# A change to a kernel

A Trainium2 kernel in Tile. Each change is traced through the code before it is run; then its result is given, and at the end why.

## The inputs

From the reference program:

~~~python
D_MODEL = 2048
BATCH = 1
SEQ = 256
DEPTH = 1
N_Q_HEADS = 16
N_KV_HEADS = 4
Q_GROUP = N_Q_HEADS // N_KV_HEADS
HEAD_DIM = 128
WINDOW = 128
BLOCK = 128
ATTN_WIDTH = N_Q_HEADS * HEAD_DIM
KV_WIDTH = N_KV_HEADS * HEAD_DIM
SSM_WIDTH = D_MODEL // 2
SSM_GROUP = 16
SSM_GROUPS = SSM_WIDTH // SSM_GROUP
SSM_STATE = 64
DT_MIN = 1e-3
DT_MAX = 1e-1
PEER_HEADS = 8
N_KEYS = 128
N_EXPERTS = N_KEYS * N_KEYS
PEER_QDIM = 256
PEER_HALF = PEER_QDIM // 2
PEER_TOPK = 16
PEER_TOKEN_BLOCK = 128
RMS_EPS = 1e-6
IN_WIDTH = ATTN_WIDTH + 2 * KV_WIDTH + SSM_WIDTH + 2 * D_MODEL
IN_SPLITS = (ATTN_WIDTH, ATTN_WIDTH + KV_WIDTH, ATTN_WIDTH + 2 * KV_WIDTH,
             ATTN_WIDTH + 2 * KV_WIDTH + SSM_WIDTH,
             ATTN_WIDTH + 2 * KV_WIDTH + SSM_WIDTH + D_MODEL)
DEPTH_2 = 2
N_MIXERS = 2
N_LAYERS_A = (DEPTH_2 + 1) // 2
N_LAYERS_B = DEPTH_2 // 2
DSA_PATTERNS = ((128, 1), (512, 4), (2048, 16))
DSA_GROUPS = len(DSA_PATTERNS)
DSA_HEADS = 16
DSA_HEAD_DIM = 128
def setup_inputs(seed=0):
    out = dict(first_inputs(seed))
    for name, value in second_inputs(seed + 1).items():
        if name != "x":
            out[name + "_2"] = value
    return out
def setup_inputs(seed=0):
    import zlib
    import numpy as np
    out = dict(_drawn_inputs(seed))
    spreads = {}
    factors = {'mix_norm_g': 4.53,
     'q_norm_g': 8.0,
     'k_norm_g': 8.0,
     'attn_sink': 5.259,
     'ssm_a_re': 8.0,
     'ssm_b_re': 3.217,
     'ssm_b_im': 3.179,
     'ssm_c_re': 3.21,
     'ssm_c_im': 3.207,
     'ffn_norm_g': 3.057,
     'mla_q_norm_2': 8.0,
     'mla_kv_norm_2': 8.0,
     'ln_g_2': 3.99,
     'ln_b_2': 3.876}
    for name, (base, spread) in spreads.items():
        noise = np.random.default_rng([zlib.crc32(name.encode()), seed]).standard_normal(out[name].shape)
        drawn = base * np.exp(spread * noise) if base else spread * noise
        out[name] = __import__('jax').numpy.asarray(drawn.astype(out[name].dtype))
    for name, factor in factors.items():
        out[name] = (out[name] * factor).astype(out[name].dtype)
    return out
~~~

## The kernel

This version passes the check below. Parts that the changes do not touch are left out, as marked.

~~~python
import math
from contextlib import ExitStack, contextmanager
import numpy as np
import concourse.bass as bass
import concourse.tile as tile
from concourse import mybir
from concourse.masks import make_identity
F32 = mybir.dt.float32
BF16 = mybir.dt.bfloat16
F32R = mybir.dt.float32r
I32 = mybir.dt.int32
U32 = mybir.dt.uint32
# ... lines 13 to 17 left out
P = 128
S = 256
D = 2048
NT = 2
KB = D // P
HEADS = 16
MAGIC = 12582912.0
NEG = 1.0e30
AHEAD = 3000
# ... lines 27 to 33 stand in the diff
    a = np.float32(v)
    c1 = (a.view(np.uint32) & np.uint32(0xFFFFF000)).view(np.float32)
    b = np.float32(v - float(c1))
    c2 = (b.view(np.uint32) & np.uint32(0xFFFFF000)).view(np.float32)
    c3 = np.float32(v - float(c1) - float(c2))
    return float(c1), float(c2), float(c3)
class ActT:
    def __init__(self, hi, lo, per=8):
        self.h, self.l, self.per = hi, lo, per
# ... lines 43 to 46 left out
    def fetch(self, n):
        while self.coming and self.done < n:
            if next(self.coming, self) is self:
                self.coming = None
            self.done += 2
    def hi(self, kb):
        return self.h[kb // self.per][:, kb % self.per, :]
    def lo(self, kb):
        return self.l[kb // self.per][:, kb % self.per, :]
def later(gen, n):
    for _ in range(n):
        yield
    yield from gen
class Lane:
    def __init__(self, rate):
        self.rate, self.credit, self.work = rate, 0.0, []
    def add(self, gen):
        self.work.append(gen)
# ... lines 65 to 76 left out
    def drain(self, left=0):
        while len(self.work) > left:
            self.step()
class Kernel:
    def __init__(self, ctx, tc, a, out):
        self.tc, self.nc, self.a, self.out = tc, tc.nc, a, out
        ep = lambda **k: ctx.enter_context(tc.tile_pool(**k))
        self.cp = ep(name="const", bufs=1)
        self.up = ep(name="units", bufs=15)
        self.wp = ep(name="wts", bufs=3)
        self.tp = ep(name="tmp", bufs=2)
        self.pa = ep(name="acc", bufs=4, space=PSUM)
        self.px = ep(name="aux", bufs=4, space=PSUM)
        self.dp = ep(name="scratch", bufs=1, space=DRAM)
        self.lanes, self.pool_lo = [], False
        self.consts()
    def lane(self, rate):
        q = Lane(rate)
        self.lanes.append(q)
        return q
# ... lines 97 to 99 left out
    def u8(self, name, shape=(P, 2048), dt=F32):
        return self.up.tile(list(shape), dt, tag="u8", name=name)
    def t4(self, name, shape=(P, 1024), dt=F32):
        return self.tp.tile(list(shape), dt, tag="t4", name=name, bufs=4)
    def t2(self, name, shape=(P, 512), dt=F32):
        return self.tp.tile(list(shape), dt, tag="t2", name=name, bufs=7)
    def t1(self, name, shape=(P, 256), dt=F32):
        return self.tp.tile(list(shape), dt, tag="t1", name=name, bufs=8)
    def t0(self, name, shape=(P, 64), dt=F32):
        return self.tp.tile(list(shape), dt, tag="t0", name=name, bufs=12)
    def tiny(self, name, shape):
        return self.tp.tile(list(shape), F32, tag="tiny", name=name, bufs=8)
    def acc(self, name="acc"):
        return self.pa.tile([P, 512], F32, tag="acc", name=name)
    def aux(self, name="aux"):
        return self.px.tile([P, 512], F32, tag="aux", name=name)
    @contextmanager
    def phase(self, name):
        with self.tc.tile_pool(name=name, bufs=1, reuse_waits="tile") as p:
            keep, self.cp = self.cp, p
            yield
            self.cp = keep
    def consts(self):
        nc, cp = self.nc, self.cp
        self.ident = cp.tile([P, P], F32, name="ident")
        make_identity(nc, self.ident)
        self.half_pi = cp.tile([P, 1], F32, name="half_pi")
# ... lines 127 to 131 left out
        with self.tc.high_priority(offset=AHEAD):
            self.nc.sync.dma_start(out=out, in_=in_)
    def copy(self, out, in_):
        self.nc.scalar.activation(out, in_, AF.Copy)
    def rsqrt(self, var, n, eps):
# ... lines 137 to 146 left out
        for k in range(3):
            src = i.bitcast(F32) if k == 0 else r
            nc.vector.scalar_tensor_tensor(q, src, -0.5, src, ALU.mult, ALU.mult)
            nc.vector.tensor_tensor(q, q, v, ALU.mult)
            nc.vector.scalar_tensor_tensor(r, q, 1.5, src, ALU.add, ALU.mult)
# ... lines 152 to 154 left out
        for tt in range(NT):
# ... lines 156 to 163 left out
    def row_stats(self, name):
        return [self.t0(name, (P, 4, 6)) for _ in range(NT)]
    def act_t(self, nk, name):
        nt = -(-nk // 8)
        k = min(nk, 8)
        hi = [self.u8(f"{name}_h{i}", (P, k, S), F32R) for i in range(nt)]
        lo = [self.u8(f"{name}_l{i}", (P, k, S), F32R) for i in range(nt)]
        return ActT(hi, lo)
    def transpose_in(self, dst, src, kbs, scale=None):
        nc = self.nc
        for k0 in kbs[::2]:
            ps = self.aux("tr")
            for j in range(2):
                for tt in range(NT):
                    o = (j * NT + tt) * P
                    nc.tensor.transpose(ps[:, o:o + P], src(tt, k0 + j), self.ident)
            if scale is None:
                pv = ps.rearrange("p (k t) -> p k t", k=2)
                i, r = divmod(k0, dst.per)
                h = dst.h[i][:, r:r + 2, :]
                self.copy(h, pv)
                nc.vector.tensor_tensor(dst.l[i][:, r:r + 2, :], pv, h.bitcast(F32), ALU.subtract)
            else:
                for j in range(2):
                    pj = ps[:, j * S:(j + 1) * S]
                    g = scale[:, k0 + j:k0 + j + 1]
                    h = dst.hi(k0 + j)
                    nc.scalar.activation(h, pj, AF.Copy, scale=g)
                    nc.vector.scalar_tensor_tensor(dst.lo(k0 + j), pj, g, h.bitcast(F32),
                                                   ALU.mult, ALU.subtract)
            yield
    def columns(self, vec, n, name, fold=False):
        nc = self.nc
        rows = self.t2(name + "_r", (n, P))
        if fold:
            self.load(rows.rearrange("k (a i) -> k a i", a=4), vec.rearrange("(a k i) -> k a i", a=4, i=32))
        else:
            self.load(rows, vec.rearrange("(k p) -> k p", p=P))
        ps = self.aux("col")
        nc.tensor.transpose(ps[:, :n], rows, self.ident[:n, :n])
# ... lines 204 to 210 stand in the diff
            if fold:
                for k in range(nk):
                    nc.sync.dma_start(out=raw[:, k], in_=w.rearrange("(a k i) n -> a k i n", a=4, i=32)[
                        :, k0 + k, :, c0:c0 + n])
            else:
                nc.sync.dma_start(out=raw, in_=w[k0 * P:(k0 + nk) * P, c0:c0 + n].rearrange(
# ... lines 217 to 245 stand in the diff
        c1, c2, c3 = _split3(k / (2.0 * math.pi))
        hr = self.t0("tn_h", (P, n), F32R)
        nc.vector.tensor_copy(hr, th)
        h = hr.bitcast(F32)
        l = self.t0("tn_l", (P, n))
        nc.vector.tensor_tensor(l, th, h, ALU.subtract)
        p = self.t0("tn_p", (P, n))
        nc.vector.tensor_scalar(p, h, c1, None, ALU.mult)
        q = self.t0("tn_q", (P, n))
        nc.vector.tensor_scalar(q, p, MAGIC, MAGIC, ALU.add, ALU.subtract)
        nc.vector.tensor_tensor(p, p, q, ALU.subtract)
# ... lines 257 to 262 left out
    def wrap(self, f, tmp):
        nc = self.nc
        nc.vector.tensor_scalar(tmp, f, MAGIC, MAGIC, ALU.add, ALU.subtract)
        nc.vector.tensor_tensor(f, f, tmp, ALU.subtract)
# ... lines 267 to 271 left out
    def exp_small(self, out, x, n):
# ... lines 273 to 277 left out
        nc.vector.tensor_scalar(k, k, MAGIC, None, ALU.subtract)
# ... lines 279 to 299 left out
    def rms_t(self, xs, st, g, name, ahead=0, fold=False):
        nc = self.nc
        h = self.act_t(KB, name)
        def make():
            with self.tc.high_priority(offset=ahead):
                r = self.rms(st)
            for c in range(4):
                xn = []
                with self.tc.high_priority(offset=ahead):
                    for tt in range(NT):
                        t = self.t2(f"{name}_n")
                        tv, xv = t, xs[tt][:, c * 512:(c + 1) * 512]
                        if fold:
# ... lines 313 to 315 left out
                        xn.append(t)
                steps = self.transpose_in(h, lambda tt, kb: xn[tt][:, (kb % 4) * P:(kb % 4 + 1) * P],
                                          range(4 * c, 4 * c + 4), g)
                for _ in range(2):
                    with self.tc.high_priority(offset=ahead):
                        next(steps)
# ... lines 322 to 348 left out
    def ssm_params(self):
        nc, a = self.nc, self.a
        N = 64
        slots = self.u8("sp", (P, 32, N))
# ... lines 353 to 361 left out
        ps = self.aux("sp")
# ... lines 363 to 421 left out
        for k in ("b_re", "b_im", "c_re", "c_im"):
            raw = self.u8("raw_" + k, (N, 2048))
# ... lines 424 to 435 left out
        for k in ("b_re", "b_im", "c_re", "c_im"):
            v = raws[k]
            if k[2] == "r":
                pair = self.u8("par_" + k[0], (P, 2, N, 16))
            dst = pair[:, 0 if k[2] == "r" else 1]
# ... lines 441 to 449 left out
    def ssm_tables(self):
# ... lines 451 to 456 left out
        for q0 in range(0, 64, 8):
# ... lines 458 to 465 left out
            sc = self.t4("ph_sc", (P, 8, 2, 64))
# ... lines 467 to 518 left out
    def ssm_states(self, fb, d, wT, sc):
# ... lines 520 to 557 left out
        lo = 0 if d else 1
# ... lines 559 to 581 left out
        self.CX, self.S = [], []
# ... lines 583 to 592 left out
        for k0 in range(0, 8, 2):
# ... lines 594 to 608 left out
    def ssm_run(self):
        nc, uT = self.nc, self.uT
        q3 = (P, 4, 2, 64)
        for fb in range(8):
# ... lines 613 to 618 left out
            kT = []
# ... lines 620 to 638 left out
            for d in range(2):
                sc = self.t2("ph", q3)
# ... lines 641 to 672 left out
        for tt in range(NT):
# ... lines 674 to 678 left out
        for tt in range(NT):
# ... lines 680 to 683 left out
    def heads_t(self, src, out, scale=None):
        nc = self.nc
        for h0 in range(0, 4, 2):
            ps = self.aux("htr")
            for j in range(2):
                for tt in range(NT):
                    o = (j * NT + tt) * P
                    nc.tensor.transpose(ps[:, o:o + P], src(tt, h0 + j), self.ident)
            pv = ps.rearrange("p (h t) -> p h t", h=2)
            if scale is None:
                self.copy(out[:, h0:h0 + 2, :], pv)
            else:
                nc.scalar.activation(out[:, h0:h0 + 2, :], pv, AF.Copy, scale=scale)
            yield
# ... lines 698 to 707 left out
    def block1_consts(self):
        nc, a, cp = self.nc, self.a, self.cp
# ... lines 710 to 721 left out
    def attention1(self, g, q, kT, v, o):
        nc = self.nc
        qT = self.t4("qT", (P, 4, S))
# ... lines 725 to 727 left out
        for tt in range(NT):
# ... lines 729 to 755 left out
        for tt, (s, inv) in enumerate(rows):
# ... lines 757 to 769 left out
    def block1(self):
# ... lines 771 to 774 left out
        hT = self.rms_t(xs, st, g, "hT", 2 * AHEAD)
# ... lines 776 to 779 left out
        att = self.lane(1.0)
        ssm.add(self.ssm_params())
        ssm.add(self.ssm_tables())
        self.pool_lo = True
# ... lines 784 to 790 left out
        kv = self.u8("kv", (P, 2, 4, S))
        kT, v = kv[:, 0], kv[:, 1].rearrange("p a b -> p (a b)").rearrange("p (t c) -> p t c", t=2)
        ps = self.dense(hT, KB, w, 2048, 512)
        k = self.head_rms(ps, "k")
        att.add(later(self.heads_t(lambda tt, h: k[:, tt, h * P:(h + 1) * P], kT, self.gk), 2))
        ps = self.dense(hT, KB, w, 2560, 512)
        for tt in range(NT):
# ... lines 798 to 800 left out
        def gate(i, c):
            ps = self.dense(hT, KB, w, 4096 + 2048 * i + c * 512, 512)
            t = self.t4("gate", (P, 2, 512))
            for tt in range(NT):
                self.copy(t[:, tt], ps[tt])
            nc.sync.dma_start(out=gates[i, :, c], in_=t)
        def gate_in(i, c):
            t = self.t4("gate_in", (P, 2, 512))
# ... lines 809 to 811 left out
        self.pool_lo = False
        ssm.drain()
# ... lines 814 to 817 left out
        for c in range(8):
            if c < 4:
                if c % 2 == 0:
                    ou = self.u8(f"o{c}", (P, 2, 2, 512))
                ps = self.dense(hT, KB, w, c * 512, 512)
                os_.append(ou[:, c % 2])
                att.add(self.attention1(c, self.head_rms(ps, "q"), kT, v, os_[c]))
            else:
                gate(1, c - 4)
        att.drain()
        for c in range(4):
            gate(0, c)
        ssm.drain()
# ... lines 831 to 833 left out
        for c in range(4):
# ... lines 835 to 838 left out
            pa = self.dense(yT, 8, a["glu_w_a"][0], c * 512, 512)
            pb = self.dense(yT, 8, a["glu_w_b"][0], c * 512, 512)
            for tt in range(NT):
                sb = self.t2("glu_b")
# ... lines 843 to 845 left out
            merged.append(m)
        oT = self.act_t(KB, "oT")
        oT.come(self.transpose_in(oT, lambda tt, kb: os_[kb // 4][:, tt, (kb % 4) * P:(kb % 4 + 1) * P], range(KB)))
        for c in range(4):
            gt = gate_in(0, c)
            ps = self.dense(oT, KB, a["w_attn_o"][0], c * 512, 512)
            for tt in range(NT):
                t = self.t2("ya")
                nc.vector.tensor_tensor(t, ps[tt], gt[:, tt], ALU.mult)
                nc.vector.tensor_tensor(merged[c][:, tt], merged[c][:, tt], t, ALU.add)
        mT = self.act_t(KB, "mT")
        mT.come(self.transpose_in(mT, lambda tt, kb: merged[kb // 4][:, tt, (kb % 4) * P:(kb % 4 + 1) * P],
                                  range(KB)))
        xs = self.load_x()
        return xs, self.add_out(mT, a["w_out"][0], xs)
    def top16(self, v, idx, s, n, name):
        nc = self.nc
        r = self.t1(name + "_rest", (P, n))
# ... lines 864 to 868 left out
    def peer_keys(self):
        nc, a = self.nc, self.a
        kT = self.u8("keysT", (P, 4, 512))
        for c in range(4):
            keys = self.t2("keys", (P, 2, 2, P))
            for f in range(2):
                self.load(keys[:, :, f, :], a[f"peer_sub_keys_{f + 1}"][0, 2 * c:2 * c + 2].rearrange("h k d -> k h d"))
            kp = self.aux("keysT")
            for h in range(2):
                for f in range(2):
                    nc.tensor.transpose(kp[:, (2 * h + f) * P:(2 * h + f + 1) * P], keys[:, h, f, :], self.ident)
            self.copy(kT[:, c], kp)
# ... lines 881 to 895 stand in the diff
            for j in range(4):
                nc.tensor.matmul(sp[:, j * P:(j + 1) * P], lhsT=qT[:, j, tt * P:(tt + 1) * P],
                                 rhs=kT[:, j * P:(j + 1) * P], start=True, stop=True)
            sc = self.t2("psc_s")
            self.copy(sc, sp)
            for h in range(2):
                v = self.t0("pv", (P, 2, 16))
                ix = self.t0("pix", (P, 2, 16), U32)
                for f in range(2):
                    self.top16(v[:, f], ix[:, f], sc[:, (2 * h + f) * P:(2 * h + f + 1) * P], P, "k")
                hh = 2 * c + h
                nc.vector.tensor_copy(R["keys"][:, tt, :, hh, :], ix)
                cand = self.t1("cand", (P, 16, 16))
                nc.vector.tensor_tensor(cand, v[:, 0, :, None].to_broadcast([P, 16, 16]),
                                        v[:, 1, None, :].to_broadcast([P, 16, 16]), ALU.add)
                self.top16(R["top"][:, tt, hh, :], R["pos"][:, tt, hh, :], cand.rearrange("p a b -> p (a b)"), 256, "c")
            yield
    def peer_select(self):
        nc, R = self.nc, self.route
        top = R["top"].rearrange("p t h k -> p (t h) k")
        e = self.t1("gate_e", (P, 16, 16))
        nc.vector.tensor_tensor(e, top, top[:, :, 0:1].to_broadcast([P, 16, 16]), ALU.subtract)
# ... lines 918 to 921 left out
        nc.vector.tensor_tensor(e, e, den[:, :, None].to_broadcast([P, 16, 16]), ALU.mult)
        pos = R["pos"].rearrange("p t h k -> p (t h k)")
        cols = [None, None, e.rearrange("p a b -> p (a b)")]
        for f in range(2):
            b = self.t1("pos_b", (P, 256), U32)
# ... lines 927 to 930 left out
            bf = self.t1("pos_f", (P, 2, 8, 16))
            nc.vector.tensor_copy(bf.rearrange("p t h k -> p (t h k)"), b)
            sel = self.t1(f"sel{f}", (P, 2, P))
            for tt in range(NT):
                eq = self.u8("pick_eq", (P, 8, 16, 16))
                nc.vector.tensor_tensor(eq, bf[:, tt, :, :, None].to_broadcast([P, 8, 16, 16]),
                                        self.ramp128[:, None, None, 0:16].to_broadcast([P, 8, 16, 16]), ALU.is_equal)
                nc.vector.tensor_tensor(eq, eq, R["keys"][:, tt, f, :, None, :].to_broadcast([P, 8, 16, 16]), ALU.mult)
                nc.vector.tensor_reduce(sel[:, tt], eq.rearrange("p h k a -> p (h k) a"), axis=AX.X, op=ALU.add)
            cols[f] = sel.rearrange("p t c -> p (t c)")
        self.route["cols"] = cols
    def peer_picks(self):
        nc, cols = self.nc, self.route["cols"]
        picks = self.cp.tile([P, 3, S], F32, name="picks")
        for k in range(3):
            ps = self.aux("pickT")
            for tt in range(NT):
                nc.tensor.transpose(ps[:, tt * P:(tt + 1) * P], cols[k][:, tt * P:(tt + 1) * P], self.ident)
            self.copy(picks[:, k], ps[:, :S])
        return picks
    def peer_route(self):
        for _ in range(N1):
            yield
        self.peer_select()
        for _ in range(N2):
            yield
        yield from self.peer_gates(self.peer_picks())
    def peer_gates(self, picks):
        nc = self.nc
        def prepare(n):
            o = self.t2("onehot", (P, 2, 2, P))
# ... lines 962 to 968 left out
        for n in range(S // 2):
# ... lines 970 to 972 left out
            ps = self.aux("gates")
# ... lines 974 to 976 left out
            self.copy(st[:, :, t0:t0 + 2].rearrange("p j t -> p t j"), ps[:, :S].rearrange("p (t j) -> p t j", t=2))
# ... lines 978 to 981 left out
    def down_rows(self, j, hf, pool):
        nc = self.nc
        w = self.a["peer_down"][0]
        src = bass.AP(tensor=w.tensor, offset=w.offset + j * D + hf * 256, ap=[[512, 4], [P * D, P], [1, 256]])
        with self.tc.high_priority(offset=AHEAD):
            raw = self.wp.tile([P, 1024], F32, tag="raw", name="rawd")
# ... lines 988 to 991 left out
            wh = self.wp.tile([P, 8, P], F32R, tag="wh", name="dh")
            wl = self.wp.tile([P, 8, P], F32R, tag="wl", name="dl")
# ... lines 994 to 1000 left out
    def peer_down(self, half, hT):
# ... lines 1002 to 1004 left out
        with self.tc.manual_schedule(engines={nc.tensor.engine}):
            for n, (j, hf) in enumerate(units):
                wh, wl = self.down_rows(half * 64 + j, hf, POOL[half](n))
# ... lines 1008 to 1013 left out
                for b in range(8):
                    kb = hf * 8 + b
# ... lines 1016 to 1024 left out
    def peer_up(self, half, A, xs):
        nc = self.nc
        rows = self.a["peer_up"][0].rearrange("(i j) d -> j i d", j=P)
        ps = [[self.acc(f"up{b}") for b in range(4)], [self.aux(f"up{b}") for b in range(4)]]
        for jq in range(16):
# ... lines 1030 to 1039 left out
            for j in range(4):
                e = jq * 4 + j
                for hf in range(2):
                    with self.tc.high_priority(offset=AHEAD):
                        raw = self.wp.tile([P, 1024], F32, tag="raw", name="rawu")
                        nc.sync.dma_start(out=raw, in_=rows[half * 64 + e, :, hf * 1024:(hf + 1) * 1024])
                        wh = self.wp.tile([P, 2, 512], F32R, tag="wh", name="uh")
                        wl = self.wp.tile([P, 2, 512], F32R, tag="wl", name="ul")
                        rv = raw.rearrange("p (b n) -> p b n", b=2)
                        self.copy(wh, rv)
                        nc.vector.tensor_tensor(wl, rv, wh.bitcast(F32), ALU.subtract)
                    for tt in range(NT):
                        wt = h[:, j, tt * P:(tt + 1) * P]
                        wlo = l[:, j, tt * P:(tt + 1) * P]
                        for b in range(2):
                            o = ps[tt][hf * 2 + b]
                            nc.tensor.matmul(o, lhsT=wt, rhs=wh[:, b], start=e == 0, stop=False)
                            nc.tensor.matmul(o, lhsT=wt, rhs=wl[:, b], start=False, stop=False)
                            nc.tensor.matmul(o, lhsT=wlo, rhs=wh[:, b], start=False, stop=e == 63)
        for tt in range(NT):
# ... lines 1060 to 1062 left out
    def peer(self, xs, st):
        nc, a, cp = self.nc, self.a, self.cp
        keysT = self.peer_keys()
        self.ramp128 = cp.tile([P, P], F32, name="ramp128")
        self.iota(self.ramp128, [[1, P]])
        g = self.columns(a["ffn_norm_g"][0], KB, "g_ffn", True)
        hT = self.rms_t(xs, st, g, "h2T", 2 * AHEAD, True)
        self.route = {"keysT": keysT, "top": cp.tile([P, 2, 8, 16], F32, name="r_top"),
                      "pos": cp.tile([P, 2, 8, 16], U32, name="r_pos"),
                      "keys": cp.tile([P, 2, 2, 8, 16], F32, name="r_keys")}
        self.gscr = self.dp.tile([P, 32, 16, 64], F32, name="gate_scratch")
        best = self.lane(1.0)
        self.pool_lo = True
        for c in range(4):
            best.add(self.peer_query(c, hT))
        best.drain()
        self.pool_lo = False
        self.lanes = []
        route = self.lane(RT)
        route.add(self.peer_route())
        for half in range(2):
            A = self.peer_down(half, hT)
            route.drain()
            self.peer_up(half, A, xs)
        self.lanes = []
    def block2_consts(self):
        nc, a, cp = self.nc, self.a, self.cp
        dist = self.t2("d2", (P, NT, S), I32)
        nc.gpsimd.iota(dist, pattern=[[P, NT], [-1, S]], base=0, channel_multiplier=1)
        fd = self.t2("d2f", (P, NT, S))
        nc.vector.tensor_copy(fd, dist)
        masks = cp.tile([P, 4, 3 * P], BF16, name="masks")
        self.mask = lambda g0, g1, tt: masks[:, g0:g1, tt * P:tt * P + (tt + 1) * P]
        bad = self.t2("d2b", (P, NT, S))
        t = self.t2("d2t", (P, NT, S))
        m = self.t2("d2m", (P, NT, S), I32)
# ... lines 1099 to 1117 left out
        inv = self.t0("inv", (P, 64))
        for i, v in enumerate(_INV):
            nc.gpsimd.memset(inv[:, i:i + 1], v)
        f = self.t1("rope_f", (P, NT, 64))
        for tt in range(NT):
            ang = self.t0("ang", (P, 64))
            nc.vector.tensor_scalar(ang, inv, pf[:, tt:tt + 1], None, ALU.mult)
            p, b = self.turns(ang, 64, 1.0)
            nc.vector.tensor_tensor(f[:, tt], p, b, ALU.add)
        self.wrap(f, self.t1("rope_w", (P, NT, 64)))
        sc = self.t1("rope_s", (P, 2, NT, 64))
        self.sincos(sc[:, 0], sc[:, 1], f)
        self.rc = cp.tile([P, NT, 2, 64], F32, name="rope_c")
        self.rs = cp.tile([P, NT, 2, 64], F32, name="rope_sn")
        self.rc2 = cp.tile([P, NT, 2, 32], F32, name="rope_c2")
        self.rs2 = cp.tile([P, NT, 2, 32], F32, name="rope_sn2")
        for c, s_, v in ((self.rc, self.rs, sc), (self.rc2, self.rs2, sc[:, :, :, ::2])):
# ... lines 1135 to 1140 stand in the diff
        shape = [P, nh, 2, half]
        t = self.t2("rope_t", shape)
        o4 = out.rearrange("p h (u e) -> p h u e", u=2)
        x4 = x.rearrange("p h (u e) -> p h u e", u=2)
        nc.vector.tensor_tensor(t, x4[:, :, ::-1, :], s_[:, tt, None].to_broadcast(shape), ALU.mult)
        nc.vector.tensor_tensor(o4, x4, c[:, tt, None].to_broadcast(shape), ALU.mult)
        nc.gpsimd.tensor_tensor(o4, o4, t, ALU.add)
    def softmax_rows(self, s, nh, den):
        nc = self.nc
        m = self.t0("sm_m", (P, nh))
        nc.vector.tensor_reduce(m, s, axis=AX.X, op=ALU.max, negate=True)
# ... lines 1152 to 1168 stand in the diff
            ps = self.dense(xT, KB, w, (3 * g + 2) * 2048 + qd * 512, 512)
            for tt in range(NT):
                self.copy(vu[:, g % 2, tt], ps[tt])
            v.append(vu[:, g % 2])
        return qk, v
    def dsa_scores(self, h, tt, qk):
        nc = self.nc
        n = (tt + 1) * P
        s = self.t4("s2", (P, 1, 3 * n))
        gs = [range(3)] if tt == 0 else [range(2), range(2, 3)]
        for gr in gs:
            sp = self.aux("sc2")[:, :len(gr) * n]
            for i, g in enumerate(gr):
                nc.tensor.matmul(sp[:, i * n:(i + 1) * n], lhsT=qk[g][:, 0, h, tt * P:(tt + 1) * P],
                                 rhs=qk[g][:, 1, h, :n], start=True, stop=True)
# ... lines 1184 to 1190 left out
    def dsa_attend(self, qd, qk, v, o):
        nc = self.nc
        units = [(h, tt) for h in range(4) for tt in range(NT)]
        ahead = self.dsa_scores(*units[0], qk)
        yield
        for i, (h, tt) in enumerate(units):
            s, den = ahead
            if i + 1 < len(units):
                ahead = self.dsa_scores(*units[i + 1], qk)
                yield
            nk = 3 * (tt + 1)
            blocks = [s[:, 0, k * P:(k + 1) * P] for k in range(nk)]
            pts = []
            for k0 in range(0, nk, 4):
                ps = self.aux("ptr")
                pts += self.probs_t(blocks[k0:k0 + 4], ps)
            op = ps[:, 384:]
            yield
            self.times_v(op, pts, [v[k // (tt + 1)][:, k % (tt + 1), h * P:(h + 1) * P] for k in range(nk)])
            c0 = qd * 512 + h * P
            nc.vector.tensor_scalar(o[tt][:, c0:c0 + P], op, den, None, ALU.mult)
            yield
    def silu_gate(self, o, ps, c0, n, p0=0):
        nc = self.nc
        for tt in range(NT):
            z = ps[tt][:, p0:p0 + n]
            t = self.t2("silu", (P, n))
            nc.scalar.activation(t, z, AF.Sigmoid)
            nc.vector.tensor_tensor(t, t, z, ALU.mult)
            oc = o[tt][:, c0:c0 + n]
            nc.vector.tensor_tensor(oc, oc, t, ALU.mult)
    def out_norm(self, y, w, xs, layer, name):
        nc, a = self.nc, self.a
        yT = self.act_t(KB, name)
        yT.come(self.transpose_in(yT, lambda tt, kb: y[tt][:, kb * P:(kb + 1) * P], range(KB)))
        gb = []
        for k in ("ln_g_2", "ln_b_2"):
# ... lines 1228 to 1230 left out
            gb.append(t)
        st = self.add_out(yT, w, xs, ALPHA)
        with self.tc.high_priority(offset=2 * AHEAD):
            mv = self.stats(st)
            r = self.rsqrt(mv[:, :, 1], NT, LN_EPS)
        xT = self.act_t(KB, name + "x") if layer == 0 else None
        pieces = [(tt, xs[tt][:, c * 512:(c + 1) * 512], gb[0][:, c * 512:(c + 1) * 512], gb[1][:, c * 512:(c + 1) * 512])
                  for c in range(4) for tt in range(NT)]
        first = pieces[:2] if layer == 0 else pieces
        for tt, x, g, b in first:
            nc.vector.scalar_tensor_tensor(x, x, mv[:, tt, 0:1], g, ALU.subtract, ALU.mult)
        for n, (tt, x, g, b) in enumerate(pieces):
            rt = r[:, tt:tt + 1]
            if n >= len(first):
                e = nc.vector if tt else nc.gpsimd
                nc.vector.tensor_scalar(x, x, mv[:, tt, 0:1], rt, ALU.subtract, ALU.mult)
# ... lines 1247 to 1251 left out
            else:
                nc.vector.scalar_tensor_tensor(x, x, rt, b, ALU.mult, ALU.add)
            if layer == 1:
                nc.sync.dma_start(out=self.out[0, tt * P:(tt + 1) * P, n // 2 * 512:(n // 2 + 1) * 512], in_=x)
        if layer == 0:
            return xT.come(self.transpose_in(xT, lambda tt, kb: xs[tt][:, kb * P:(kb + 1) * P], range(KB)))
    def x_t(self, xs, name):
        xT = self.act_t(KB, name)
        return xT.come(self.transpose_in(xT, lambda tt, kb: xs[tt][:, kb * P:(kb + 1) * P], range(KB)))
# ... lines 1261 to 1271 stand in the diff
            ps = self.dense(xT, KB, self.a["dsa_w_in_2"][0], 9 * 2048 + c * 512, 512)
            self.silu_gate(o, ps, c * 512, 512)
        self.lanes = []
        return self.out_norm(o, self.a["dsa_w_out_2"][0], xs, 0, "y2T")
    def mla_latent(self, ps, gk, name):
        nc = self.nc
        g = self.columns(self.a[gk][0], 4, name + "_g")
        t = self.t4(name, (P, NT, 512))
        st = [self.t0("st_lat", (P, 1, 6)) for _ in range(NT)]
        for tt in range(NT):
            nc.vector.bn_stats(st[tt][:, 0, :], ps[tt])
        r = self.rms(st)
        for tt in range(NT):
            nc.vector.tensor_scalar(t[:, tt], ps[tt], r[:, tt:tt + 1], None, ALU.mult)
        u = self.u8(name + "T", (P, 2, 4, S), F32R)
        c = ActT([u[:, 0]], [u[:, 1]])
# ... lines 1288 to 1323 stand in the diff
            n = (tt + 1) * P
            s = self.t2("s3", (P, 2, n))
            den = self.tiny("den3", (P, 2))
            for h in range(2):
                hs = slice(h * 64, h * 64 + 64)
                ss = self.aux("sc3")[:, :n]
                nc.tensor.matmul(ss, lhsT=qT[:, h, tt * P:(tt + 1) * P], rhs=kT[:, h, :n], start=True, stop=False)
                nc.tensor.matmul(ss, lhsT=qp[hs, tt * P:(tt + 1) * P], rhs=kpT[hs, :n], start=False, stop=True)
                nc.vector.scalar_tensor_tensor(s[:, h], ss, 192.0 ** -0.5, self.mask(3, 4, tt)[:, 0], ALU.mult, ALU.add)
            self.softmax_rows(s, 2, den)
            rows.append((s, den))
        yield
        for tt, (s, den) in enumerate(rows):
            nk = tt + 1
            pts = self.probs_t([s[:, h, k * P:(k + 1) * P] for h in range(2) for k in range(nk)], self.aux("ptr"))
            yield
            op = self.aux("o3")
            for h in range(2):
                self.times_v(op[:, h * P:(h + 1) * P], pts[h * nk:(h + 1) * nk], [v[:, k, h, :] for k in range(nk)])
                cs = slice(hp * 256 + h * P, hp * 256 + (h + 1) * P)
                oh = op[:, h * P:(h + 1) * P]
                if hp < 7:
                    nc.vector.scalar_tensor_tensor(o[tt][:, cs], oh, den[:, h:h + 1], z[tt][:, cs], ALU.mult, ALU.mult)
                else:
                    nc.vector.tensor_scalar(o[tt][:, cs], oh, den[:, h:h + 1], None, ALU.mult)
    def silu(self, z, ps, c0, n, p0=0):
        nc = self.nc
        for tt in range(NT):
            x = ps[tt][:, p0:p0 + n]
            zc = z[tt][:, c0:c0 + n]
            nc.scalar.activation(zc, x, AF.Sigmoid)
            nc.vector.tensor_tensor(zc, zc, x, ALU.mult)
    def mla(self, xs, xT):
        nc, a = self.nc, self.a
        w = a["mla_w_in_2"][0]
        lat = self.lane(1.0)
        cq, t = self.mla_latent(self.dense(xT, KB, w, 0, 512), "mla_q_norm_2", "cq")
        lat.add(later(t, 2))
        ckv, t = self.mla_latent(self.dense(xT, KB, w, 512, 512), "mla_kv_norm_2", "ckv")
        lat.add(later(t, 2))
        ps = self.dense(xT, KB, w, 1024, 448)
        lat.drain()
        z = [self.u8(f"z{tt}") for tt in range(NT)]
        o = [self.u8(f"mo{tt}") for tt in range(NT)]
        kp = self.t1("kpe", (P, NT, 2, 64))
        for tt in range(NT):
            self.rope(kp[:, tt, 0:1, :], ps[tt][:, None, 0:64], tt, 1, 32)
            nc.gpsimd.tensor_copy(kp[:, tt, 1], kp[:, tt, 0])
        self.silu(z, ps, 0, 384, 64)
        kpT = self.cp.tile([P, S], F32, name="kpT")
        def turn():
            pk = self.aux("kpT")
            for tt in range(NT):
                nc.tensor.transpose(pk[:, tt * P:(tt + 1) * P], kp[:, tt].rearrange("p h e -> p (h e)"), self.ident)
            self.copy(kpT, pk[:, :S])
            yield
        lat.add(later(turn(), 2))
        att = self.lane(1.0)
        for k in ((384, 512), 0, 1, 2, (896, 512), 3, 4, (1408, 384), 5, 6, 7):
            if isinstance(k, tuple):
                c0, n = k
                self.silu(z, self.dense(xT, KB, w, 1088 + c0, n), c0, n)
            else:
                att.drain(1)
                att.add(self.mla_pair(k, cq, ckv, kpT, z, o))
        att.rate = 2.0
        ps = self.dense(xT, KB, w, 1088 + 1792, 256)
        att.drain()
# ... lines 1392 to 1394 left out
    def run(self):
# ... lines 1396 to 1399 left out
        with self.phase("block2_c"):
            self.block2_consts()
            xT = self.dsa(xs)
            self.mla(xs, xT)
def kernel(**inputs):
    import concourse.bacc as bacc
    from concourse.bass_utils import run_bass_kernel_spmd
    nc = bacc.Bacc("TRN2", target_bir_lowering=False, num_devices=1)
    arrays, args = {}, {}
    for name, v in inputs.items():
        v = np.ascontiguousarray(v)
        arrays["in_" + name] = v
        args[name] = nc.dram_tensor("in_" + name, v.shape, mybir.dt.from_np(v.dtype), kind="ExternalInput").ap()
# ... lines 1413 to 1417 left out
~~~

## The check

Each version is built for the chip and then run in the instruction-level simulator with its race detector on. The run must end, and the outputs must be finite and agree with the reference within bounds. A version can fail by a data race, a semaphore race, a deadlock, NaN or inf, wrong values, a read of memory that it has not written, or a refusal by the build. The simulator fills memory that was never written with NaN and refuses most reads of bytes that still belong to an earlier tile. Tile gives a tile its slot at its first write; tiles of one tag take their slots in the order in which the code first writes them, while other ready work may be reordered; a deadlock over slots is found when the kernel is built.

## Change 1, to the kernel above

~~~diff
--- before.py
+++ after.py
@@ -27,7 +27,7 @@
 RMS_EPS = 1e-6
 LN_EPS = 1e-5
 POOL = (lambda n: 8 if n < 40 else (5 + n % 2), lambda n: 4)
-N1, N2, RT = 24, 28, 1.5
+N1, N2, RT = 20, 32, 1.6
 ALPHA = float(np.float32(4.0 ** 0.25))
 _INV = [float(v) for v in (np.float32(1.0) / np.float32(10000.0) ** (np.arange(0, 128, 2, dtype=np.float32) / np.float32(128)))]
 def _split3(v):
@@ -204,7 +204,7 @@
         c = self.cp.tile([P, n], F32, name=name)
         nc.vector.tensor_copy(c, ps[:, :n])
         return c
-    def weights(self, w, k0, nk, c0, n, fold=False):
+    def weights(self, w, k0, nk, c0, n, fold=False, pair=0):
         nc = self.nc
         with self.tc.high_priority(offset=AHEAD):
             raw = self.wp.tile([P, nk, n], F32, tag="raw", name="raw")
@@ -217,29 +217,45 @@
                     "(k p) n -> p k n", p=P))
             wh = self.wp.tile([P, nk, n], F32R, tag="wh", name="wh")
             wl = self.wp.tile([P, nk, n], F32R, tag="wl", name="wl")
-            self.copy(wh, raw)
-            if self.pool_lo and nk == 2:
-                nc.vector.tensor_tensor(wl[:, 0], raw[:, 0], wh[:, 0].bitcast(F32), ALU.subtract)
-                nc.gpsimd.tensor_tensor(wl[:, 1], raw[:, 1], wh[:, 1].bitcast(F32), ALU.subtract)
-            else:
-                nc.vector.tensor_tensor(wl, raw, wh.bitcast(F32), ALU.subtract)
+            parts = [(raw, wh, wl)]
+            if pair:
+                two = lambda v: v.rearrange("p k (h e) -> p k h e", h=2)
+                parts = [(two(raw)[:, :, :, :pair], two(wh[:, :, :2 * pair]), two(wl[:, :, :2 * pair])),
+                         (two(raw)[:, :, :, pair:], two(wh[:, :, 2 * pair:]), two(wl[:, :, 2 * pair:]))]
+            for r, h, l in parts:
+                self.copy(h, r)
+                if self.pool_lo and nk == 2:
+                    nc.vector.tensor_tensor(l[:, 0], r[:, 0], h[:, 0].bitcast(F32), ALU.subtract)
+                    nc.gpsimd.tensor_tensor(l[:, 1], r[:, 1], h[:, 1].bitcast(F32), ALU.subtract)
+                else:
+                    nc.vector.tensor_tensor(l, r, h.bitcast(F32), ALU.subtract)
         return wh, wl
-    def dense(self, x, nk, w, c0, n, fold=False):
-        nc = self.nc
-        ps = [self.acc() for _ in range(NT)]
+    def products(self, x, nk, w, c0, n, jobs, fold=False, pair=0):
+        nc = self.nc
         for k0 in range(0, nk, 2):
             x.fetch(k0 + 6)
-            wh, wl = self.weights(w, k0, 2, c0, n, fold)
+            wh, wl = self.weights(w, k0, 2, c0, n, fold, pair)
             for j in range(2):
                 kb = k0 + j
-                for tt in range(NT):
-                    h = x.hi(kb)[:, tt * P:(tt + 1) * P]
-                    l = x.lo(kb)[:, tt * P:(tt + 1) * P]
-                    o = ps[tt][:, :n]
-                    nc.tensor.matmul(o, lhsT=h, rhs=wh[:, j], start=kb == 0, stop=False)
-                    nc.tensor.matmul(o, lhsT=h, rhs=wl[:, j], start=False, stop=False)
-                    nc.tensor.matmul(o, lhsT=l, rhs=wh[:, j], start=False, stop=kb == nk - 1)
+                first, last = kb == 0, kb == nk - 1
+                for o, tt, part in jobs:
+                    h, l = part(wh[:, j]), part(wl[:, j])
+                    if tt is None:
+                        steps = ((h, x.hi(kb)), (h, x.lo(kb)), (l, x.hi(kb)))
+                    else:
+                        xh, xl = (v[:, tt * P:(tt + 1) * P] for v in (x.hi(kb), x.lo(kb)))
+                        steps = ((xh, h), (xh, l), (xl, h))
+                    for i, (a, b) in enumerate(steps):
+                        nc.tensor.matmul(o, lhsT=a, rhs=b, start=first and i == 0, stop=last and i == 2)
             self.tick()
+    def dense(self, x, nk, w, c0, n):
+        ps = [self.acc() for _ in range(NT)]
+        self.products(x, nk, w, c0, n, [(ps[tt][:, :n], tt, lambda v: v) for tt in range(NT)])
+        return ps
+    def dense_t(self, x, nk, w, c0, fold=False):
+        ps = [self.acc().rearrange("p (h t) -> p h t", h=2) for _ in range(2)]
+        self.products(x, nk, w, c0, 512, [(ps[b // 2][:, b % 2], None, lambda v, b=b: v[:, b * P:(b + 1) * P])
+                                          for b in range(4)], fold)
         return ps
     def turns(self, th, n, k):
         nc = self.nc
@@ -881,15 +897,14 @@
         return kT
     def peer_query(self, c, hT):
         nc, a = self.nc, self.a
-        ps = self.dense(hT, KB, a["peer_w_query"][0], c * 512, 512, True)
-        q = self.t4("pq", (P, 2, 512))
-        for tt in range(NT):
-            self.copy(q[:, tt], ps[tt])
-        return self.peer_best(c, q)
-    def peer_best(self, c, q):
-        nc, a, R = self.nc, self.a, self.route
+        ps = self.dense_t(hT, KB, a["peer_w_query"][0], c * 512, True)
         qT = self.t4("pqT", (P, 4, S))
-        yield from self.heads_t(lambda tt, h: q[:, tt, h * P:(h + 1) * P], qT)
+        for b in range(2):
+            self.copy(qT[:, 2 * b:2 * b + 2], ps[b])
+        return self.peer_best(c, qT)
+    def peer_best(self, c, qT):
+        nc, R = self.nc, self.route
+        yield
         kT = R["keysT"][:, c]
         for tt in range(NT):
             sp = self.aux("psc")
@@ -1135,6 +1150,30 @@
             for u in range(2):
                 nc.vector.tensor_copy(c[:, :, u], v[:, 1])
                 nc.vector.tensor_scalar(s_[:, :, u], v[:, 0], 1.0 if u else -1.0, None, ALU.mult)
+        self.turned = {}
+        for half, c, s_ in ((64, self.rc, self.rs), (32, self.rc2, self.rs2)):
+            tabs = []
+            for v in (c, s_[:, :, ::-1]):
+                ps = self.aux("tabT")
+                for tt in range(NT):
+                    r = self.t1("tab", (P, P // (2 * half), 2, half))
+                    nc.vector.tensor_copy(r, v[:, tt, None].to_broadcast([P, P // (2 * half), 2, half]))
+                    nc.tensor.transpose(ps[:, tt * P:(tt + 1) * P], r.rearrange("p h u e -> p (h u e)"), self.ident)
+                t = cp.tile([P, S], F32, name="tabT")
+                self.copy(t, ps[:, :S])
+                tabs.append(t)
+            self.turned[half] = tabs
+    def rope_t(self, out, x, half):
+        nc = self.nc
+        c, s_ = self.turned[half]
+        n = x.shape[1]
+        t = self.t2("rope_u", (P, n, S))
+        for p0 in range(0, P, half):
+            q0 = p0 ^ half
+            nc.vector.tensor_tensor(t[p0:p0 + half], x[q0:q0 + half],
+                                    s_[q0:q0 + half, None].to_broadcast([half, n, S]), ALU.mult)
+        nc.vector.tensor_tensor(out, x, c[:, None].to_broadcast([P, n, S]), ALU.mult)
+        nc.gpsimd.tensor_tensor(out, out, t, ALU.add)
     def rope(self, out, x, tt, nh, half):
         nc = self.nc
         c, s_ = (self.rc, self.rs) if half == 64 else (self.rc2, self.rs2)
@@ -1152,17 +1191,15 @@
         for h in range(nh):
             nc.scalar.activation(s[:, h], s[:, h], AF.Exp, bias=m[:, h:h + 1], accum_out=den[:, h:h + 1])
         nc.vector.reciprocal(den, den)
-    def dsa_quad(self, qd, xT, heads):
-        nc, w = self.nc, self.a["dsa_w_in_2"][0]
+    def dsa_quad(self, qd, xT):
+        w = self.a["dsa_w_in_2"][0]
         qk, v = [], []
         for g in range(3):
             t = self.u8(f"qk{g}", (P, 2, 4, S))
             for i in range(2):
-                ps = self.dense(xT, KB, w, (3 * g + i) * 2048 + qd * 512, 512)
-                r = self.t4("roped", (P, 2, 4, P))
-                for tt in range(NT):
-                    self.rope(r[:, tt], ps[tt].rearrange("p (h e) -> p h e", h=4), tt, 4, 64)
-                heads.add(later(self.heads_t(lambda tt, h, r=r: r[:, tt, h, :], t[:, i]), 1))
+                ps = self.dense_t(xT, KB, w, (3 * g + i) * 2048 + qd * 512)
+                for b in range(2):
+                    self.rope_t(t[:, i, 2 * b:2 * b + 2], ps[b], 64)
             qk.append(t)
             if g % 2 == 0:
                 vu = self.u8(f"v{g}", (P, 2, 2, 512))
@@ -1261,11 +1298,10 @@
     def dsa(self, xs):
         xT = self.x_t(xs, "x2T")
         o = [self.u8(f"do{tt}") for tt in range(NT)]
-        heads, att = self.lane(1.0), self.lane(1.0)
+        att = self.lane(1.0)
         for qd in range(4):
-            qk, v = self.dsa_quad(qd, xT, heads)
-            heads.drain()
-            att.add(self.dsa_attend(qd, qk, v, o))
+            qk, v = self.dsa_quad(qd, xT)
+            att.add(later(self.dsa_attend(qd, qk, v, o), 1))
         for c in range(4):
             if c == 3:
                 att.drain()
@@ -1288,36 +1324,27 @@
         return c, self.transpose_in(c, lambda tt, kb: t[:, tt, kb * P:(kb + 1) * P], range(4), g)
     def mla_pair(self, hp, cq, ckv, kpT, z, o):
         nc, a = self.nc, self.a
-        psq = self.dense(cq, 4, a["mla_w_uq_2"][0], hp * 384, 384)
-        pskv = self.dense(ckv, 4, a["mla_w_ukv_2"][0], hp * 512, 512)
-        tm = self.t4("mq", (P, NT, 2, P))
-        tp = self.t1("mqp", (P, NT, 2, 64))
-        tk = self.t4("mk", (P, NT, 2, P))
+        ps = [self.acc() for _ in range(2)]
+        two = ps[0].rearrange("p (h t) -> p h t", h=2)
+        heads = lambda v: v.rearrange("p (h e) -> p h e", h=2)
+        self.products(cq, 4, a["mla_w_uq_2"][0], hp * 384, 384,
+                      [(two[:, h], None, lambda v, h=h: v[:, h * P:(h + 1) * P]) for h in range(2)]
+                      + [(ps[1][:, :S], None, lambda v: v[:, 2 * P:])], pair=P)
+        qk = self.t4("mqk", (P, 2, 2, S))
+        self.copy(qk[:, 0], two)
+        qp = self.t1("mqpT", (P, 1, S))
+        self.rope_t(qp, ps[1][:, None, :S], 32)
+        ps = [self.acc() for _ in range(2)]
+        two = ps[0].rearrange("p (h t) -> p h t", h=2)
+        self.products(ckv, 4, a["mla_w_ukv_2"][0], hp * 512, 512,
+                      [(two[:, h], None, lambda v, h=h: heads(v)[:, h, 0:P]) for h in range(2)]
+                      + [(ps[1][:, tt * S:(tt + 1) * S], tt, lambda v: heads(v)[:, :, P:2 * P]) for tt in range(NT)])
+        self.copy(qk[:, 1], two)
         v = self.t4("mv", (P, NT, 2, P))
-        for tt in range(NT):
-            qv = psq[tt][:, :384].rearrange("p (h e) -> p h e", h=2)
-            kv = pskv[tt].rearrange("p (h e) -> p h e", h=2)
-            self.copy(tm[:, tt], qv[:, :, 0:P])
-            self.rope(tp[:, tt], qv[:, :, P:192], tt, 2, 32)
-            self.copy(tk[:, tt], kv[:, :, 0:P])
-            self.copy(v[:, tt], kv[:, :, P:2 * P])
-        return self.mla_attend(hp, tm, tp, tk, v, kpT, z, o)
-    def mla_attend(self, hp, tm, tp, tk, v, kpT, z, o):
-        nc = self.nc
-        qT = self.t2("mqT", (P, 2, S))
-        kT = self.t2("mkT", (P, 2, S))
-        qp = self.t1("mqpT", (P, S))
-        for dst, src in ((qT, tm), (kT, tk)):
-            ps = self.aux("mtr")
-            for h in range(2):
-                for tt in range(NT):
-                    nc.tensor.transpose(ps[:, (h * 2 + tt) * P:(h * 2 + tt + 1) * P], src[:, tt, h, :], self.ident)
-            self.copy(dst, ps.rearrange("p (h t) -> p h t", h=2))
-            yield
-        ps = self.aux("mtr")
-        for tt in range(NT):
-            nc.tensor.transpose(ps[:, tt * P:(tt + 1) * P], tp[:, tt].rearrange("p h e -> p (h e)"), self.ident)
-        self.copy(qp, ps[:, :S])
+        self.copy(v, ps[1].rearrange("p (k h e) -> p k h e", k=NT, h=2))
+        return self.mla_attend(hp, qk[:, 0], qp[:, 0], qk[:, 1], v, kpT, z, o)
+    def mla_attend(self, hp, qT, qp, kT, v, kpT, z, o):
+        nc = self.nc
         yield
         rows = []
         for tt in range(NT):
~~~

### Trace

1. The diff in order.
 - `N1, N2, RT` becomes 20, 32, 1.6: yield counts and rate of the PEER routing lane.
 - `weights` gains `pair`: `raw`, `wh`, `wl` keep their tags and sizes, and the columns of `wh`/`wl` may be permuted.
 - `products` replaces the loop in `dense`; `dense_t` uses two `acc` banks, each viewed as `[P, 2, 256]`.
 - `peer_query` drops `pq` and its transposes and copies from PSUM to `pqT`; `peer_best` begins with a bare `yield`.
 - `block2_consts` adds `self.turned`: one `aux` bank per table, `t1` tiles named `tab`, and four tiles `cp.tile([P, S], F32, name="tabT")`.
 - `rope_t` is new: a `t2` temporary, with partition halves exchanged.
 - `dsa_quad` and `dsa` lose the `heads` lane; attention is delayed by `later(..., 1)`.
 - `mla_pair`/`mla_attend` produce transposed q and k straight from `products`, in `mqk` and `mqpT`, and v in `mv`.

2. Routing counts. `N1` and `N2` count only bare yields around `peer_select` and `peer_picks`. Their total was 52 and is 52 again. `route.drain()` comes before `peer_up`, so leftover work is still traced before its use. The counts change placement only.

3. `pair` in `weights`. For `uq`, n=384, nk=2 and pair=128. `two(raw)` is `[P,2,2,192]`, and its `:128` part goes to `wh[:, :, :256]` viewed as `[P,2,2,128]`. The remainder, 64 wide, goes to `wh[:, :, 256:]` viewed as `[P,2,2,64]`. The parts cover 256+128=384 columns, so every byte of `wh` and `wl` is written before a matmul reads it. Jobs 0 and 1 take columns 0:128 and 128:256; the third takes 256:384, which holds both heads' rotary parts. The indices close.

4. Operand shapes. In `dense_t`, lhsT is `wh[:, j][:, b*P:(b+1)*P]`, 128×128 F32R, and rhs is `x.hi(kb)`, 128×256 F32R. The result has M=128 and N=256, which is `ps[b//2][:, b%2]`. The `ckv` value jobs have lhsT 128×128 and rhs `[P,2,128]`, 256 columns, written to `ps[1][:, tt*256:(tt+1)*256]`. Each output stays inside one 2 KiB bank.

5. Do the groups of one bank disturb each other? In `dense_t` at kb=0, job b=0 issues `start=True` to columns 0:256 of bank `ps[0]`, then two accumulating matmuls. Job b=1 then issues `start=True` to columns 256:512 of the same bank on the same 128 partitions. The Trainium skill, page "PSUM — Partial Sum Buffer", states that a first matmul clears the written bits of the whole 2 KiB bank in the quadrants it writes, not only of its own columns. The bits of columns 0:256 are therefore clear when kb=1 begins. Job 0's first matmul at kb=1 has `start=False`, finds the bits clear, and overwrites the kb=0 sum. From there to kb=15 it accumulates normally. Blocks 0 and 2 thus lose rows 0 to 127 of a 2048-row contraction, while blocks 1 and 3 are whole. Two matmuls into one bank of one tile keep their traced order in the queue, and matmuls complete in issue order, so this does not depend on the schedule.

6. The same order in `mla_pair`: `two[:, 0]` and `two[:, 1]` share `ps[0]`, with nk=4, so head 0 loses one quarter of its q contraction and one quarter of its k. The value jobs tt=0 and tt=1 share `ps[1]`, so token tile 0 loses kb=0. The rotary job is alone in its bank and is whole. On a chip these are finite wrong values, also in PEER query scores that pick experts. The old `dense` gave each tt its own `acc` tile and had no second open group in a bank.

7. `rope_t` operands. For half=64, p0=0 reads x and s_ at 64:128 and writes t at 0:64; p0=64 does the reverse. For half=32 the pairs are 0/32, 32/0, 64/96 and 96/64. Both inputs of each instruction start at one partition, and all of `t` is written. The table comes from `s_[:, :, ::-1]`, so row q holds the factor belonging to row p, and the sign agrees with `rope`. GpSimd touches only `out` and `t`, both SBUF. Nothing fails here, provided the tables are live.

8. Are the tables live? `cp` is `self.cp`, the pool that `phase("block2_c")` opens with `bufs=1`. The loop runs half=64 then 32, with v = c then reversed s_. That makes four calls `t = cp.tile([P, S], F32, name="tabT")`, without a tag. A default tag comes from the name; taking it from the assigned variable `t` gives the same result, one tag for all four. Tiles of one tag share `bufs` slots, here one slot of 1 KiB per partition. All the other persistent tables printed in this function (`rope_c`, `rope_sn`, `rope_c2`, `rope_sn2`, `masks`) have names of their own.

9. Slot trace. Tile 1 (cosine, half 64) takes the slot at its first write, `self.copy(t, ps[:, :S])`. Tile 2's copy needs the slot, hence tile 1's release, which depends on every reader of tile 1. The readers are the `c[:, None]` multiplies in every `rope_t(..., 64)` of `dsa_quad`: 4 quads × 3 groups × 2 × 2 = 48 calls. The first call also multiplies by `s_`, which is tile 2, before its `acc` bank can be released.

10. Can those 48 readers finish without tile 2? Each x is an `acc` tile, and `acc` has 4 slots. The first two `dense_t` calls fill all 4, and each bank is released only after all its multiplies, two of which read tile 2. The third `dense` needs a free bank, so later readers of tile 1 never become ready. Tile 2 waits for tile 1's last reader, and that reader waits for banks held by readers of tile 2. The cycle closes, and tiles 3 and 4 stand behind it. No reordering breaks it.

11. Remaining places. `peer_best` receives `qT` already copied. In `dsa`, `later(..., 1)` delays tracing by one yield and leaves the data dependences in place. `mqk` is 2·2·256=1024 floats and fits `t4`; `mqpT` is 256 floats and fits `t1`.

12. Weighing. Two faults hold on every schedule: the single `tabT` slot for four tables that live together, and the second `start` clearing the bits of an open group. The slot cycle is met while the kernel is built, before any value is computed, so it ranks first. The forecast is a deadlock over the `tabT` slot; if the tiles somehow had separate slots, the second fault would remain.

Verdict before the run: it deadlocks (chance of passing: 3 in 100).

### Result

The version deadlocked.

~~~text
DeadlockException: Deadlock detected!
Tile tabT_24037 (needed by I-24038, InstActivation from kernel.py::135) is waiting for a slot of tag 'tabT' (without tag= or offset=, a tile's tag is its name) of pool 'block2_c' (bufs=1); all of that tag's slots are held by tabT_24028.
Tile acc_24625 (needed by I-24633, InstMatmult from kernel.py::249) is waiting for a slot of tag 'acc' (without tag= or offset=, a tile's tag is its name) of pool 'acc' (bufs=4); all of that tag's slots are held by acc_24064, acc_24065, acc_24372, acc_24373.
Tile wh_24683 (needed by I-24685, InstActivation from kernel.py::135) is waiting for a slot of tag 'wh' (without tag= or offset=, a tile's tag is its name) of pool 'wts' (bufs=3); all of that tag's slots are held by wh_24629, wh_24647, wh_24665.
Tile raw_24735 (needed by I-24736, InstDMACopy from kernel.py::216) is waiting for a slot of tag 'raw' (without tag= or offset=, a tile's tag is its name) of pool 'wts' (bufs=3); all of that tag's slots are held by raw_24681, raw_24699, raw_24717.
If the tiles on a line above must be live at the same time, raise bufs= for their tag or give some of them another tag.
  line 1441, in kernel: with tile.TileContext(nc) as tc, ExitStack() as ctx:
~~~

## Trying a fix

Steps 8 to 10 found it: tabT_24037 waits for the `bufs=1` slot of tabT_24028 in `block2_c`, while acc_24625 waits for four held banks. Each table needs its own name. Steps 5 and 6 give the second fault: one `start` per shared bank is needed.

~~~diff
--- before.py
+++ after.py
@@ -239,5 +239,5 @@
                 kb = k0 + j
                 first, last = kb == 0, kb == nk - 1
-                for o, tt, part in jobs:
+                for o, tt, part, opens in jobs:
                     h, l = part(wh[:, j]), part(wl[:, j])
                     if tt is None:
@@ -247,13 +247,13 @@
                         steps = ((xh, h), (xh, l), (xl, h))
                     for i, (a, b) in enumerate(steps):
-                        nc.tensor.matmul(o, lhsT=a, rhs=b, start=first and i == 0, stop=last and i == 2)
+                        nc.tensor.matmul(o, lhsT=a, rhs=b, start=opens and first and i == 0, stop=last and i == 2)
             self.tick()
     def dense(self, x, nk, w, c0, n):
         ps = [self.acc() for _ in range(NT)]
-        self.products(x, nk, w, c0, n, [(ps[tt][:, :n], tt, lambda v: v) for tt in range(NT)])
+        self.products(x, nk, w, c0, n, [(ps[tt][:, :n], tt, lambda v: v, True) for tt in range(NT)])
         return ps
     def dense_t(self, x, nk, w, c0, fold=False):
         ps = [self.acc().rearrange("p (h t) -> p h t", h=2) for _ in range(2)]
-        self.products(x, nk, w, c0, 512, [(ps[b // 2][:, b % 2], None, lambda v, b=b: v[:, b * P:(b + 1) * P])
+        self.products(x, nk, w, c0, 512, [(ps[b // 2][:, b % 2], None, lambda v, b=b: v[:, b * P:(b + 1) * P], b % 2 == 0)
                                           for b in range(4)], fold)
         return ps
@@ -1143,6 +1143,6 @@
         sc = self.t1("rope_s", (P, 2, NT, 64))
         self.sincos(sc[:, 0], sc[:, 1], f)
-        self.rc = cp.tile([P, NT, 2, 64], F32, name="rope_c")
-        self.rs = cp.tile([P, NT, 2, 64], F32, name="rope_sn")
+        self.rc = self.t1("rope_c", (P, NT, 2, 64))
+        self.rs = self.t1("rope_sn", (P, NT, 2, 64))
         self.rc2 = cp.tile([P, NT, 2, 32], F32, name="rope_c2")
         self.rs2 = cp.tile([P, NT, 2, 32], F32, name="rope_sn2")
@@ -1160,5 +1160,5 @@
                     nc.vector.tensor_copy(r, v[:, tt, None].to_broadcast([P, P // (2 * half), 2, half]))
                     nc.tensor.transpose(ps[:, tt * P:(tt + 1) * P], r.rearrange("p h u e -> p (h u e)"), self.ident)
-                t = cp.tile([P, S], F32, name="tabT")
+                t = cp.tile([P, S], F32, name=f"tabT{half}_{len(tabs)}")
                 self.copy(t, ps[:, :S])
                 tabs.append(t)
@@ -1329,6 +1329,6 @@
         heads = lambda v: v.rearrange("p (h e) -> p h e", h=2)
         self.products(cq, 4, a["mla_w_uq_2"][0], hp * 384, 384,
-                      [(two[:, h], None, lambda v, h=h: v[:, h * P:(h + 1) * P]) for h in range(2)]
-                      + [(ps[1][:, :S], None, lambda v: v[:, 2 * P:])], pair=P)
+                      [(two[:, h], None, lambda v, h=h: v[:, h * P:(h + 1) * P], h == 0) for h in range(2)]
+                      + [(ps[1][:, :S], None, lambda v: v[:, 2 * P:], True)], pair=P)
         qk = self.t4("mqk", (P, 2, 2, S))
         self.copy(qk[:, 0], two)
@@ -1338,6 +1338,6 @@
         two = ps[0].rearrange("p (h t) -> p h t", h=2)
         self.products(ckv, 4, a["mla_w_ukv_2"][0], hp * 512, 512,
-                      [(two[:, h], None, lambda v, h=h: heads(v)[:, h, 0:P]) for h in range(2)]
-                      + [(ps[1][:, tt * S:(tt + 1) * S], tt, lambda v: heads(v)[:, :, P:2 * P]) for tt in range(NT)])
+                      [(two[:, h], None, lambda v, h=h: heads(v)[:, h, 0:P], h == 0) for h in range(2)]
+                      + [(ps[1][:, tt * S:(tt + 1) * S], tt, lambda v: heads(v)[:, :, P:2 * P], tt == 0) for tt in range(NT)])
         self.copy(qk[:, 1], two)
         v = self.t4("mv", (P, NT, 2, P))
~~~

Four names give four slots, and the second group in a bank overwrites cleared bits instead of clearing its neighbour's. The tables add 3 KiB per partition over the failing version; the printed pools would then pass 208 KiB, so `rope_c` and `rope_sn`, now read only while tables are built, move to `t1` and return 2 KiB. Left-out constants could still overflow, and a reordered opening matmul would give wrong values; both look less likely than a pass. Chance of passing: 77 in 100.

The patched version stopped with an error in the simulator.

~~~text
RuntimeError: I-7998: start=False matmul into acc_7641 outside an open accumulation group in that PSUM bank (none started, already stopped, or the data belongs to another group): missing start=True?
~~~

### A second try, on top of the first

The build now completes, so the `tabT` deadlock and the space risk are gone; the patch for the second fault fell short. I-7998 is a `start=False` matmul into acc_7641 with no open group for its data. The first try made the second group of a shared bank begin with `start=opens and first and i == 0`, which is false there. Overwriting cleared bits is sound by the written-bits rule; the check refuses a `start=False` matmul outside an open accumulation group (none started, or already stopped), and in the first try the first group of a shared bank kept its own `stop`, which comes before the second group's last matmuls. Two groups that each open with their own `start=True` in one bank were the fault of steps 5 and 6. Both demands hold together only when each group has a bank to itself, or so it seems from this message. `dense_t` needs four banks, the `uq` products three and the `ukv` products four, and tag `acc` has four. The same sharing is mended in all three places.

~~~diff
--- before.py
+++ after.py
@@ -239,5 +239,5 @@
                 kb = k0 + j
                 first, last = kb == 0, kb == nk - 1
-                for o, tt, part, opens in jobs:
+                for o, tt, part in jobs:
                     h, l = part(wh[:, j]), part(wl[:, j])
                     if tt is None:
@@ -247,13 +247,13 @@
                         steps = ((xh, h), (xh, l), (xl, h))
                     for i, (a, b) in enumerate(steps):
-                        nc.tensor.matmul(o, lhsT=a, rhs=b, start=opens and first and i == 0, stop=last and i == 2)
+                        nc.tensor.matmul(o, lhsT=a, rhs=b, start=first and i == 0, stop=last and i == 2)
             self.tick()
     def dense(self, x, nk, w, c0, n):
         ps = [self.acc() for _ in range(NT)]
-        self.products(x, nk, w, c0, n, [(ps[tt][:, :n], tt, lambda v: v, True) for tt in range(NT)])
+        self.products(x, nk, w, c0, n, [(ps[tt][:, :n], tt, lambda v: v) for tt in range(NT)])
         return ps
     def dense_t(self, x, nk, w, c0, fold=False):
-        ps = [self.acc().rearrange("p (h t) -> p h t", h=2) for _ in range(2)]
-        self.products(x, nk, w, c0, 512, [(ps[b // 2][:, b % 2], None, lambda v, b=b: v[:, b * P:(b + 1) * P], b % 2 == 0)
+        ps = [self.acc()[:, None, :S] for _ in range(4)]
+        self.products(x, nk, w, c0, 512, [(ps[b][:, 0], None, lambda v, b=b: v[:, b * P:(b + 1) * P])
                                           for b in range(4)], fold)
         return ps
@@ -900,6 +900,6 @@
         ps = self.dense_t(hT, KB, a["peer_w_query"][0], c * 512, True)
         qT = self.t4("pqT", (P, 4, S))
-        for b in range(2):
-            self.copy(qT[:, 2 * b:2 * b + 2], ps[b])
+        for b in range(4):
+            self.copy(qT[:, b:b + 1], ps[b])
         return self.peer_best(c, qT)
     def peer_best(self, c, qT):
@@ -1199,6 +1199,6 @@
             for i in range(2):
                 ps = self.dense_t(xT, KB, w, (3 * g + i) * 2048 + qd * 512)
-                for b in range(2):
-                    self.rope_t(t[:, i, 2 * b:2 * b + 2], ps[b], 64)
+                for b in range(4):
+                    self.rope_t(t[:, i, b:b + 1], ps[b], 64)
             qk.append(t)
             if g % 2 == 0:
@@ -1325,22 +1325,23 @@
     def mla_pair(self, hp, cq, ckv, kpT, z, o):
         nc, a = self.nc, self.a
-        ps = [self.acc() for _ in range(2)]
-        two = ps[0].rearrange("p (h t) -> p h t", h=2)
+        ps = [self.acc() for _ in range(3)]
         heads = lambda v: v.rearrange("p (h e) -> p h e", h=2)
         self.products(cq, 4, a["mla_w_uq_2"][0], hp * 384, 384,
-                      [(two[:, h], None, lambda v, h=h: v[:, h * P:(h + 1) * P], h == 0) for h in range(2)]
-                      + [(ps[1][:, :S], None, lambda v: v[:, 2 * P:], True)], pair=P)
+                      [(ps[h][:, :S], None, lambda v, h=h: v[:, h * P:(h + 1) * P]) for h in range(2)]
+                      + [(ps[2][:, :S], None, lambda v: v[:, 2 * P:])], pair=P)
         qk = self.t4("mqk", (P, 2, 2, S))
-        self.copy(qk[:, 0], two)
+        for h in range(2):
+            self.copy(qk[:, 0, h], ps[h][:, :S])
         qp = self.t1("mqpT", (P, 1, S))
-        self.rope_t(qp, ps[1][:, None, :S], 32)
-        ps = [self.acc() for _ in range(2)]
-        two = ps[0].rearrange("p (h t) -> p h t", h=2)
+        self.rope_t(qp, ps[2][:, None, :S], 32)
+        ps = [self.acc() for _ in range(4)]
         self.products(ckv, 4, a["mla_w_ukv_2"][0], hp * 512, 512,
-                      [(two[:, h], None, lambda v, h=h: heads(v)[:, h, 0:P], h == 0) for h in range(2)]
-                      + [(ps[1][:, tt * S:(tt + 1) * S], tt, lambda v: heads(v)[:, :, P:2 * P], tt == 0) for tt in range(NT)])
-        self.copy(qk[:, 1], two)
+                      [(ps[h][:, :S], None, lambda v, h=h: heads(v)[:, h, 0:P]) for h in range(2)]
+                      + [(ps[2 + tt][:, :S], tt, lambda v: heads(v)[:, :, P:2 * P]) for tt in range(NT)])
+        for h in range(2):
+            self.copy(qk[:, 1, h], ps[h][:, :S])
         v = self.t4("mv", (P, NT, 2, P))
-        self.copy(v, ps[1].rearrange("p (k h e) -> p k h e", k=NT, h=2))
+        for tt in range(NT):
+            self.copy(v[:, tt], heads(ps[2 + tt][:, :S]))
         return self.mla_attend(hp, qk[:, 0], qp[:, 0], qk[:, 1], v, kpT, z, o)
     def mla_attend(self, hp, qT, qp, kT, v, kpT, z, o):
~~~

Every group now opens its own bank with `start=True`, so no open group loses its bits. The new risk is a slot cycle: one call can take all four `acc` banks. Their readers need only earlier tables, temporaries and attention, and attention uses `aux`, so the banks come free before the next products. SBUF use is unchanged. A hidden fault in the rotated layout or in the tile counts of `dsa` remains possible, but a pass is more likely. Chance of passing: 83 in 100.

The patched version passed the check.

The passing run confirms that four table names and one bank per open group suffice; the patched version was not run on a chip. It cures both faults and keeps the transposed products. It gives up spare `acc` banks: `dense_t` takes all four, each half used. "Both demands hold together only when each group has a bank to itself" is too strong: groups that finish one after another may share one, as in `psc`, and by the written-bits rule so may groups in different quadrants. Moving `rope_c` and `rope_sn` was not tested alone.

## Why change 1 failed

By the message, a tile without a tag takes its name as tag, so tiles that live together in a `bufs=1` pool need different names or tags, or a higher `bufs` for the tag they share. Before the change, `block2_consts` gave its persistent tables names of their own, and `dense` gave each open group its own bank. The second rule, from the Trainium skill's PSUM page, is that a group's opening matmul clears the written bits of the whole bank in its quadrants. The deadlock stops the build, so nothing reaches a chip.

The trace in hindsight. Steps 8 to 10 decided it, and the message confirms them. Step 5 is false for one caller: "Blocks 0 and 2 thus lose rows 0 to 127" holds in `dsa_quad`, but `peer_query` passes `fold=True`, where kb=0 holds rows 0:32, 512:544, 1024:1056 and 1536:1568. Its rule rests on the Trainium skill's PSUM page; no run had distinct table names and both groups of a bank opened by `start=True`, so that fault was not met in a run. The first try, with one `start` per bank, was refused by the simulator; the patched version separates the banks.

To carry over. When a change creates tiles in a loop and keeps them all, check that each gets its own name or tag or that `bufs` covers all that live together, then follow which accumulator banks its readers hold. Check too that no group opens with `start=True` in a bank and quadrant where another is still accumulating.
